# A change to a kernel

A Trainium2 kernel in raw Bass. Each change is traced through the code before it is run; then its result is given, and at the end why.

## The inputs

From the reference program:

~~~python
D_MODEL = 2048
BATCH = 1
SEQ = 256
DEPTH = 1
GLA_W = 3 * D_MODEL // 8
MLSTM_W = 3 * D_MODEL // 8
SGU_W = D_MODEL - GLA_W - MLSTM_W
GLA_HEADS = 4
GLA_DV = GLA_W // GLA_HEADS
GLA_DK = GLA_DV // 2
GLA_GATE_RANK = 16
GLA_GATE_TAU = 16.0
MLSTM_HEADS = 4
MLSTM_DV = MLSTM_W // MLSTM_HEADS
MLSTM_DK = MLSTM_DV // 2
CONV_WIDTH = 4
SGU_GROUPS = 4
SGU_CH = SGU_W // SGU_GROUPS
SGU_BLOCK = 128
REC_CHUNK = 64
D_FF = -(-8 * D_MODEL // 768) * 256
EPS = 1e-6
kernel_name = "hymba_style_gla_mlstm_gmlp_hybrid"
_drawn_inputs = setup_inputs
def setup_inputs(seed: int = 0) -> dict:
    key = jax.random.key(seed)
    ks = jax.random.split(key, 20)
    L, D = DEPTH, D_MODEL
    nrm = lambda k, shape, scale: jax.random.normal(k, shape, jnp.float32) * scale
    p = sum(_proj_sizes())
    gk = GLA_HEADS * GLA_DK
    mk = MLSTM_HEADS * MLSTM_DK
    return {
        "x": nrm(ks[0], (BATCH, SEQ, D), 1.0),
        "norm_mix": 1.0 + nrm(ks[1], (L, D), 0.1),
        "w_in": nrm(ks[2], (L, D, p), D ** -0.5),
        "gla_a2": nrm(ks[3], (L, GLA_GATE_RANK, gk), GLA_GATE_RANK ** -0.5),
        "gla_ab": nrm(ks[4], (L, gk), 0.1),
        "gla_norm": 1.0 + nrm(ks[5], (L, GLA_W), 0.1),
        "ml_conv": nrm(ks[6], (L, CONV_WIDTH, 2 * mk), CONV_WIDTH ** -0.5),
        "ml_ib": nrm(ks[7], (L, MLSTM_HEADS), 0.1),
        "ml_fb": 3.0 + 3.0 * jax.random.uniform(ks[8], (L, MLSTM_HEADS), jnp.float32),
        "ml_norm": 1.0 + nrm(ks[9], (L, MLSTM_W), 0.1),
        "sgu_ln_g": 1.0 + nrm(ks[10], (L, SGU_W), 0.1),
        "sgu_ln_b": nrm(ks[11], (L, SGU_W), 0.1),
        "sgu_w": nrm(ks[12], (L, SGU_GROUPS, SGU_BLOCK, SGU_BLOCK), SGU_BLOCK ** -0.5),
        "sgu_b": 1.0 + nrm(ks[13], (L, SGU_GROUPS, SGU_BLOCK), 0.1),
        "w_out": nrm(ks[14], (L, D, D), D ** -0.5),
        "norm_ffn": 1.0 + nrm(ks[15], (L, D), 0.1),
        "w_gu": nrm(ks[16], (L, D, 2 * D_FF), D ** -0.5),
        "w_down": nrm(ks[17], (L, D_FF, D), D_FF ** -0.5),
        "norm_final": 1.0 + nrm(ks[18], (D,), 0.1),
    }
def setup_inputs(seed=0):
    import zlib
    import numpy as np
    out = dict(_drawn_inputs(seed))
    spreads = {}
    factors = {'gla_ab': 3.929, 'ml_ib': 64.0, 'sgu_ln_b': 2.737}
    for name, (base, spread) in spreads.items():
        noise = np.random.default_rng([zlib.crc32(name.encode()), seed]).standard_normal(out[name].shape)
        drawn = base * np.exp(spread * noise) if base else spread * noise
        out[name] = __import__('jax').numpy.asarray(drawn.astype(out[name].dtype))
    for name, factor in factors.items():
        out[name] = (out[name] * factor).astype(out[name].dtype)
    return out
~~~

## The kernel

This version passes the check below. Parts that the changes do not touch are left out, as marked.

~~~python
from contextlib import ExitStack
import concourse.bass as bass
from concourse import mybir
F32 = mybir.dt.float32
F32R = mybir.dt.float32r
I8 = mybir.dt.int8
ALU = mybir.AluOpType
ACT = mybir.ActivationFunctionType
AX_X = mybir.AxisListType.X
P = 128
D = 2048
T = 256
NB = T // P
# ... lines 14 to 20 left out
FF = 5632
EPS = 1e-6
KC = D // P
FC = FF // P
GW = 512
UC = 2
R = 4
# ... lines 28 to 32 left out
IN_GROUPS = [(GQ, GW, 0), (GW, GW, GW), (2048, 272, 2048), (1024, GW, 1024), (1536, GW, 1536),
# ... lines 34 to 36 left out
UPG = KC // UC
UPD = FC // UC
NG_IN, NG_OUT, NG_FF, NG_DN = len(IN_GROUPS), D // GW, FF // GW, D // GW
# ... lines 40 to 50 stand in the diff
AT_IF, AT_RAW, AT_AM, AT_MB = 66, 74, 78, 87
CONV_AT = [79, 84, 88, 93]
# ... lines 53 to 59 stand in the diff
LAST = 3
OUT_ORDER = [(n, k) for n in (0, 1) for k in MIX_A + MIX_C] + [(n, k) for n in (0, 1) for k in MIX_B] \
    + [(n, k) for n in (2, 3) for k in range(UPG)]
OUT_DONE = [U_OUT + max(i for i, (m, _k) in enumerate(OUT_ORDER) if m == n) + 1 for n in range(NG_OUT)]
SUMMED = 9
def down_order():
    out, q, v = [], U_DN, V_DN
    odd = [1, 3, 5, 7, 9, 11, 13, 15, 17, 19]
    for half in range(2):
        lead = odd[:2] if half == 0 else []
        between = odd[len(lead):len(lead) + SUMMED - 1]
        rest = sorted(set(range(UPD)) - set(range(0, 2 * SUMMED, 2)) - set(lead) - set(between))
        groups = [("pair", k) for k in lead]
        for i in range(SUMMED):
            groups.append(("seven", 2 * i))
            if i < SUMMED - 1:
                groups.append(("pair", between[i]))
        alone = (2, LAST)[half]
        groups += [("pair", k) for k in rest[:-alone]]
        groups += [("left", k) for k in rest[-alone:]] + [("right", k) for k in rest[-alone:]]
        for kind, k in groups:
# ... lines 81 to 86 left out
for _kind, _half, _k, _q, _v in DOWN:
    SLOT_OF[_q] = _v
    if _kind in ("pair", "seven"):
# ... lines 90 to 96 left out
def hybrid_layer(nc, x, norm_mix, w_in, gla_a2, gla_ab, gla_norm, ml_conv, ml_ib, ml_fb, ml_norm,
                 sgu_ln_g, sgu_ln_b, sgu_w, sgu_b, w_out, norm_ffn, w_gu, w_down, norm_final, out):
    ctx = ExitStack()
    with ctx:
# ... lines 101 to 103 left out
        def sem(name):
            if name not in sems:
                sems[name] = ctx.enter_context(nc.semaphore(name))
            return sems[name]
# ... lines 108 to 127 left out
        raw = sb("raw", [P, R, UC * GW], align=1024)
        w_hi = sb("w_hi", [P, R, UC * GW], F32R)
        w_lo = sb("w_lo", [P, R, UC * GW], F32R)
        wide = ExitStack()
        hT_hi = sb("hT_hi", [P, KC, T], F32R, wide)
        hT_lo = sb("hT_lo", [P, KC, T], F32R, wide)
# ... lines 134 to 138 left out
        x1 = sb("x1", [P, NB, D], where=resid)
        resid.close()
        ff_sum = sb("ff_sum", [P, 2, UC, GW])
        ff_hi = sb("ff_hi", [P, UC, 4, P], F32R)
        ff_lo = sb("ff_lo", [P, UC, 4, P], F32R)
# ... lines 144 to 164 left out
        actT_hi = sb("actT_hi", [P, FC, T], F32R, late, align=1024)
        actT_lo = sb("actT_lo", [P, FC, T], F32R, late, align=1024)
# ... lines 167 to 173 left out
        actT_lo32 = sb("actT_lo32", [P, FC, T], F32, plain, align=1024)
# ... lines 175 to 192 left out
        def a21(t, g0, g1):
            return t[:, 0:4 * SUMMED, :].rearrange("p (g c) t -> p g c t", c=4)[:, g0:g1, 0, P:2 * P]
        def summands(g0, g1):
# ... lines 196 to 201 stand in the diff
            return tok[:, b, GV:GV + GW]
        mraw = gwork[:, 0:2 * H * PAD].rearrange("p (g t) -> p g t", g=2 * H)
        cumf = cum[:, :, :].rearrange("p h t -> p (h t)")
        qTf = qT[:, :, :].rearrange("p h t -> p (h t)")
        kTf = kT[:, :, :].rearrange("p h t -> p (h t)")
        acc = ctx.enter_context(nc.psum_tensor("acc", [P, 4, GW], F32))
        mx = ctx.enter_context(nc.psum_tensor("mx", [P, 4, GW], F32))
        loaded = [sem(f"w_loaded{s}") for s in range(R)]
        hi_ready, lo_ready, unit_used = sem("w_hi_ready"), sem("w_lo_ready"), sem("unit_used")
        def weights(w, row0, c0, width):
            return w[row0:row0 + UC * P, bass.ds(c0, width)].rearrange("(k p) n -> p k n", p=P)
        block = ctx.enter_context(nc.Block())
        @block.sync
        def _(sp):
            def load(w, u, slot, row0, c0, width, first=False):
                if not first:
                    sp.wait_ge(lo_ready, u - R + 1)
                sp.dma_start(raw[:, slot, 0:UC * width].rearrange("p (k n) -> p k n", k=UC),
                             weights(w, row0, c0, width)).then_inc(loaded[slot], 16)
            def load_x(b, part):
                c0, width = X_PARTS[part]
                sp.dma_start(xin[:, b, c0:c0 + width],
                             x[b * P:(b + 1) * P, c0:c0 + width]).then_inc(sem(f"x_loaded{b}{part}"), 16)
            load_x(0, 0)
            sp.dma_start(rowsN[:, :], norm_mix.rearrange("(c p) -> c p", p=P)).then_inc(sem("norm_loaded"), 16)
            for u in range(U_OUT):
# ... lines 228 to 230 left out
                c0, width, _at = IN_GROUPS[u // UPG]
                if u == 0:
                    sp.dma_start(raw[:, 0, 0:GW], w_in[0:P, 0:GW]).then_inc(sem("w_first_upper"), 16)
                    sp.dma_start(raw[:, 0, GW:2 * GW], w_in[P:2 * P, 0:GW]).then_inc(loaded[0], 16)
                else:
                    load(w_in, u, u % R, (u % UPG) * UC * P, c0, width, first=u < R)
            u = U_OUT
            for n, k in OUT_ORDER:
                load(w_out, u, u % R, k * UC * P, n * GW, GW)
                u += 1
# ... lines 241 to 251 stand in the diff
                    else:
                        load_ff(j, k, i, kind == "up")
            def load_down(n, k, q):
                sp.wait_ge(lo_ready, SLOT_OF.get(q - R, V_DN + q - R - U_DN) + 1)
                sp.dma_start(raw[:, q % R, :].rearrange("p (k n) -> p k n", k=UC),
                             weights(w_down, k * UC * P, n * GW, GW)).then_inc(loaded[q % R], 16)
            for kind, half, k, q, _v in DOWN:
                if kind in ("pair", "seven"):
# ... lines 260 to 263 left out
            def store(b, q):
                sp.dma_start(out[b * P:(b + 1) * P, q * GW:(q + 1) * GW],
                             x1[:, b, q * GW:(q + 1) * GW]).then_inc(sem("y_stored"), 16)
            for q in range(2):
                sp.wait_ge(sem("y0_by_dve"), q + 1)
                store(0, q)
            for q in range(2):
                sp.wait_ge(sem("y0_by_act"), q + 1)
                store(0, 2 + q)
            sp.wait_ge(sem("y1_by_dve"), 1)
            store(1, 0)
            sp.wait_ge(sem("y1_by_act"), 1)
            store(1, 2)
            sp.wait_ge(sem("y1_by_dve"), 2)
            store(1, 1)
            sp.wait_ge(sem("y_stored"), 16 * 4 * NB)
        @block.gpsimd
        def _(pool):
# ... lines 282 to 343 left out
            rsqrt_mean(rs_h, ms_h, tot_h, D, EPS, sem("rs_h_ready"))
            pool.wait_ge(sem("residual_added"), 2 * NG_OUT)
            for b in range(NB):
# ... lines 347 to 352 stand in the diff
            pool.dma_start(nf_row[:, :], norm_final.partition_broadcast(P)).then_inc(sem("nf_loaded"), 16)
            for b in range(NB):
                pool.wait_ge(sem("ms_f_ready"), b + 1)
# ... lines 356 to 358 left out
        def _(act):
            act.dma_start(xin[:, 1, 0:X_PARTS[0][1]], x[P:2 * P, 0:X_PARTS[0][1]]).then_inc(sem("x_loaded10"), 16)
            act.wait_ge(sem("ident_ready"), 1)
            act.activation(stat[:, 88:89], ident[:, 0:1], ACT.Copy).then_inc(sem("table_warm"), 1)
            def high(u, slot, width, uses, fresh=False):
                act.wait_ge(loaded[slot], uses)
                if not fresh:
                    act.wait_ge(unit_used, u - R + 1)
                act.activation(w_hi[:, slot, 0:UC * width], raw[:, slot, 0:UC * width], ACT.Copy)\
                   .then_inc(hi_ready, 1)
            def transposed_high(bank, c, dst, scale, done):
                for i in range(2):
                    act.activation(dst[:, c + i, :], mx[:, bank, i * T:(i + 1) * T], ACT.Copy, scale=scale(c + i))\
# ... lines 372 to 375 left out
            def evacuate(g):
                _c0, width, at = IN_GROUPS[g]
                act.wait_ge(unit_used, (g + 1) * UPG)
# ... lines 379 to 412 left out
            for b in range(KC // 2):
                act.wait_ge(sem("xT_psum"), b + 1)
                transposed_high(b % 4, 2 * b, hT_hi, lambda c: cols[:, c:c + 1], sem("hT_hi_ready"))
                if b == 0:
                    act.wait_ge(sem("w_first_upper"), 16)
                    act.activation(w_hi[:, 0, 0:GW], raw[:, 0, 0:GW], ACT.Copy).then_inc(sem("w_first_hi"), 1)
# ... lines 419 to 422 left out
            for u in range(UPG, U_FF):
# ... lines 424 to 461 left out
                if u == AT_RAW + 4:
                    act.wait_ge(sem("ml_raw_psum"), 1)
                    act.wait_ge(sem("ml_pad"), 1)
                    act.activation(mraw[:, 0:H, 3:3 + T], mx[0:DK, 0:2, :].rearrange("p k (h t) -> p (k h) t", t=T),
                                   ACT.Copy).then_inc(sem("ml_q_raw"), 1)
# ... lines 467 to 498 left out
                if u == AT_O_B + 3:
                    act.wait_ge(sem("ml_o"), 1)
                    act.activation(den.rearrange("p (k h) -> p k h", h=2), mx[:, :, 2 * DV:2 * DV + 2], ACT.Copy)\
# ... lines 502 to 511 left out
            def gate_silu(used, gates_read=None):
                act.wait_ge(unit_used, used)
                if gates_read is not None:
                    act.wait_ge(sem("act_ready"), gates_read)
# ... lines 516 to 525 stand in the diff
                    if k == 3:
                        out_squares(NG_OUT - 1)
                    if k == 6:
                        out_high(NG_OUT - 1)
                    if k == 11:
                        act.wait_ge(sem("rs_h_ready"), 1)
                        gate_silu(U_FF + UPG)
# ... lines 533 to 552 stand in the diff
                        ff_high(j, i + 1, v + 1, GW)
# ... lines 554 to 566 stand in the diff
                               accum_out=ss_f[:, b * NG_DN + n:b * NG_DN + n + 1]).then_inc(sem("f_squared"), 1)
                act.wait_ge(sem("f_squared"), 2 * n + b + 1)
            def down_squares(n):
                for b in range(NB):
                    down_square(n, b)
            def down_high(v, q, c0=0):
                act.wait_ge(loaded[q % R], 16 * (q // R + 1))
                act.wait_ge(unit_used, v - R + 1)
                act.activation(w_hi[:, v % R, c0:UC * GW], raw[:, q % R, c0:UC * GW], ACT.Copy).then_inc(hi_ready, 1)
            def sum_high(v, src, made):
                act.wait_ge(sem("w_sums"), made)
                act.wait_ge(unit_used, v - R + 1)
                act.activation(w_hi[:, v % R, :], src[:, :, :].rearrange("p k n -> p (k n)"), ACT.Copy).then_inc(hi_ready, 1)
            def summand_high(g0, g1):
                act.wait_ge(unit_used, V_DN)
                act.wait_ge(sem("act_lo"), NG_FF - 1)
                for hi, _lo, s in summands(g0, g1):
                    act.activation(hi, s, ACT.Copy).then_inc(sem("s_hi_ready"), 1)
# ... lines 585 to 602 left out
            def scaled(b, q, done):
                y = x1[:, b, q * GW:(q + 1) * GW]
                act.activation(y, y, ACT.Copy, scale=rs_f[:, b:b + 1]).then_inc(done, 1)
# ... lines 606 to 617 left out
        def _(dve):
            chain = [0]
            def step(ins):
                chain[0] += 1
                ins.then_inc(sem("dve_chain"), 1)
            def settle():
                dve.wait_ge(sem("dve_chain"), chain[0])
            def low(u, slot, width):
                dve.wait_ge(hi_ready, u + 1)
                dve.tensor_tensor(w_lo[:, slot, 0:UC * width], raw[:, slot, 0:UC * width],
                                  w_hi[:, slot, 0:UC * width].bitcast(F32), ALU.subtract).then_inc(lo_ready, 1)
# ... lines 629 to 708 left out
            for u in range(UPG, U_FF):
# ... lines 710 to 792 left out
                if u in CONV_AT:
# ... lines 794 to 798 left out
                    for tap in range(1, 4):
                        for c, dst in pair:
                            dve.wait_ge(sem("dve_chain"), chain[0] - 1 if tap < 3 or c % 2 == 0 else chain[0])
                            w = cols96[:, H + 8 * tap + c:H + 8 * tap + c + 1]
                            ins = dve.scalar_tensor_tensor(out=dst, in0=mraw[:, c, tap:tap + T], scalar=w, in1=dst,
# ... lines 804 to 825 left out
                for at, buf, col, name in ((AT_V, gl_v, 0, "v"), (AT_U, gl_u, MQ, "u")):
                    for b in range(NB):
# ... lines 828 to 833 left out
                        if u == at + 4 + b:
                            dve.wait_ge(sem(f"gelu_tanh_{name}"), b + 1)
                            ins = dve.scalar_tensor_tensor(out=src, in0=buf(b), scalar=1.0, in1=src,
# ... lines 837 to 916 left out
            def activate_folded(groups, used):
                for b in range(NB):
                    if b == 0:
                        dve.wait_ge(sem("up_block0"), groups)
                        dve.wait_ge(sem("up_folded"), groups * 2)
                    else:
                        dve.wait_ge(unit_used, used)
                    dve.tensor_tensor(up_part(b), acc[:, 2 + b, :], up_part(b), ALU.add).then_inc(sem("up_whole"), 1)
                    if b == 0:
                        dve.wait_ge(sem("gate_used"), groups * 2 + 2)
                        dve.wait_ge(sem("actT_psum"), groups)
                    dve.wait_ge(sem("up_whole"), groups * 2 + (b - 1))
                    dve.scalar_tensor_tensor(out=act_tok[:, b, :], in0=up_part(b), scalar=rs_h[:, b:b + 1],
                                             in1=gate_s[:, b, :], op0=ALU.mult, op1=ALU.mult)\
                       .then_inc(sem("act_ready"), 1)
            def activate(used, gates_done):
                dve.wait_ge(unit_used, used)
                dve.wait_ge(sem("gate_used"), gates_done)
                for b in range(NB):
# ... lines 936 to 961 stand in the diff
                dve.wait_ge(sem("x1T_psum"), NG_OUT)
                dve.wait_ge(sem("h2T_lo_ready"), KC)
                full = ff_sum[:, 0, :, :].rearrange("p k n -> p (k n)")
                tiles = full.rearrange("p (k c b n) -> p k c b n", k=UC, c=2, b=NB)
                a11, a21_, a12_, a22_ = (tiles[:, :, c, b, :] for c in range(2) for b in range(NB))
                s1, s3, s2, s4 = (ff_sum[:, 1, :, :].rearrange("p k (s n) -> p k s n", s=4)[:, :, i, :] for i in range(4))
                step(dve.tensor_tensor(full, hT_hi[:, 0:4, :].rearrange("p c t -> p (c t)").bitcast(F32),
                                       hT_lo[:, 0:4, :].rearrange("p c t -> p (c t)").bitcast(F32), ALU.add))
                settle()
                dve.tensor_tensor(s1, a21_, a22_, ALU.add).then_inc(sem("ff_sums_made"), 1)
                dve.tensor_tensor(s3, a11, a21_, ALU.subtract).then_inc(sem("ff_sums_made"), 1)
                dve.wait_ge(sem("ff_sums_made"), 1)
# ... lines 974 to 984 stand in the diff
                    low(U_FF + k, k % R, GW)
                    if k == 3:
                        out_add(NG_OUT - 1)
# ... lines 988 to 990 left out
                        dve.tensor_reduce(out=tot_h, in_=ss_h.rearrange("p (b n) -> p b n", b=NB), axis=AX_X,
                                          op=ALU.add).then_inc(sem("tot_h_ready"), 1)
                    if k == 11:
# ... lines 994 to 1045 stand in the diff
                        ff_sum_low(j, 0, v + 2)
                        ff_sum_low(j, 1, v + 3)
                    if kind == "gate" and k == 4:
# ... lines 1049 to 1069 stand in the diff
                else:
                    dve.wait_ge(unit_used, used)
                dst = x1[:, b, n * GW:(n + 1) * GW]
                dve.tensor_tensor(dst, acc[:, 2 * (n % 2) + b, :], dst, ALU.add).then_inc(sem("residual_added"), 1)
# ... lines 1074 to 1079 left out
            def down_low(v, q, c0=0):
                dve.wait_ge(hi_ready, v + 1)
                dve.tensor_tensor(w_lo[:, v % R, c0:UC * GW], raw[:, q % R, c0:UC * GW],
                                  w_hi[:, v % R, c0:UC * GW].bitcast(F32), ALU.subtract).then_inc(lo_ready, 1)
            def sum_low(v, src):
                dve.wait_ge(hi_ready, v + 1)
                dve.tensor_tensor(w_lo[:, v % R, :], src[:, :, :].rearrange("p k n -> p (k n)"),
                                  w_hi[:, v % R, :].bitcast(F32), ALU.subtract).then_inc(lo_ready, 1)
            def weight_sums(q, made, earlier):
                a = q % R
                if earlier is None:
                    dve.wait_ge(sem("act_ready"), 2 * NG_FF)
                else:
                    dve.wait_ge(lo_ready, earlier + 4)
                dve.wait_ge(loaded[a], 16 * (q // R + 1))
                dve.wait_ge(loaded[a + 1], 16 * (q // R + 1))
                dve.tensor_tensor(gate_s[:, :, :], raw[:, a + 1, :].rearrange("p (k n) -> p k n", k=UC),
                                  raw[:, a:a + 2, 0:GW], ALU.subtract).then_inc(sem("w_sums"), 1)
                dve.wait_ge(sem("actT_psum"), NG_FF)
                dve.wait_ge(sem("w_sums"), made - 1)
# ... lines 1100 to 1103 left out
            def summand_low(batch):
                for i, (hi, lo, s) in enumerate(summands(*SPLIT[batch])):
                    dve.wait_ge(sem("s_hi_ready"), 3 * batch + i + 1)
                    dve.tensor_tensor(lo, s, hi.bitcast(F32), ALU.subtract).then_inc(sem("s_lo_ready"), 1)
# ... lines 1108 to 1110 left out
            def fold_banks(half, used):
                p1, p5, p6, p7 = (mx[:, i, :] for i in range(4))
                x, t6, t7 = folded_parts(half)
                dve.wait_ge(unit_used, used)
                dve.wait_ge(sem("x1_back"), 16 * NB)
# ... lines 1116 to 1186 left out
        def _(pe):
# ... lines 1188 to 1203 left out
            def opening_unit(u):
                slot, tbs = u % R, [slice(b * P, (b + 1) * P) for b in range(NB)]
# ... lines 1206 to 1428 left out
            def act_transposed(ready, banks_read=None):
                pe.wait_ge(sem("act_ready"), ready)
                if banks_read is not None:
                    pe.wait_ge(sem("act_lo"), banks_read)
                for i in range(4):
                    for b in range(NB):
                        ins = transpose(mx[:, i // 2, (i % 2) * T + b * P:(i % 2) * T + (b + 1) * P],
                                        act_tok[:, b, i * P:(i + 1) * P], P)
                ins.then_inc(sem("actT_psum"), 1)
            def first_gate_up():
                for k in range(2 * UPG):
                    if k == 0:
                        pe.wait_ge(sem("residual_added"), 2 * (NG_OUT - 1))
                    if k == UPG:
                        pe.wait_ge(sem("residual_added"), 2 * NG_OUT)
                    if k < UPG:
                        pe.wait_ge(sem("h2T_lo_ready"), UC * (k + 1))
                    unit(U_FF + k, k % R, GW, hT_hi, hT_lo, UC * (k % UPG), 2 * (k // UPG), k % UPG == 0, k % UPG == UPG - 1)
                    if k == 2:
                        x1_transposed(NG_OUT - 1)
            def ff_product(o, a, w, first, last):
                pe.matmul(o, a[0], w[0], start=first, stop=False)
                pe.matmul(o, a[0], w[1], start=False, stop=False)
# ... lines 1452 to 1482 stand in the diff
                ins.then_inc(unit_used, 1)
# ... lines 1484 to 1502 stand in the diff
                opened.add((half, bank))
                o = (acc if bank < 4 else mx)[:, bank % 4, :]
                pe.matmul(o, a[0], w[0], start=first, stop=False)
                pe.matmul(o, a[0], w[1], start=False, stop=False)
                return pe.matmul(o, a[1], w[0], start=False, stop=last)
            def down_unit(v, k, half, right, last):
                pe.wait_ge(lo_ready, v + 1)
                for b in range(NB):
                    for i in range(UC):
                        a = [t[:, UC * k + i, b * P:(b + 1) * P] for t in (actT_hi, actT_lo)]
                        w = [t[:, v % R, i * GW:(i + 1) * GW] for t in (w_hi, w_lo)]
                        ins = product(2 * right + b, a, w, half, last and i == UC - 1)
                ins.then_inc(unit_used, 1)
            def down_seven(v, k, half, last, first):
                g = k // 2
                s1, s3 = ((s_hi[:, g, i, :], s_lo[:, g, i, :]) for i in range(2))
                s2, s4 = ((s_hi[:, g, 2 + i, :], t[:, 4 * g, P:2 * P]) for i, t in enumerate((actT_hi, actT_lo)))
                a11, a12_, a22_ = ((actT_hi[:, c, tb], actT_lo[:, c, tb])
# ... lines 1521 to 1523 left out
                pe.wait_ge(lo_ready, v + 1)
                if first:
                    pe.wait_ge(sem("act_lo"), NG_FF)
# ... lines 1527 to 1532 left out
                product(0, a12_, w(v, 1), half, False).then_inc(unit_used, 1)
                pe.wait_ge(lo_ready, v + 2)
                if first and half == 1:
                    pe.wait_ge(sem("residual_added"), 2 * NG_OUT + 3)
                product(2, s4, w(v + 1, 1), half, False).then_inc(unit_used, 1)
                pe.wait_ge(lo_ready, v + 3)
                product(5, s1, w(v + 2, 0), half, last)
                product(7, s3, w(v + 2, 1), half, last).then_inc(unit_used, 1)
                pe.wait_ge(lo_ready, v + 4)
                product(6, s2, w(v + 3, 0), half, last)
                product(1, a22_, w(v + 3, 1), half, False).then_inc(unit_used, 1)
            pe.wait_ge(sem("act_lo"), NG_FF - 1)
            pe.wait_ge(sem("gate_used"), 2 * NG_FF)
            for i, (kind, half, k, q, v) in enumerate(DOWN):
# ... lines 1547 to 1549 left out
                if kind in ("pair", "left"):
                    if half == 0 and k >= UPD - 2:
                        pe.wait_ge(sem("act_lo"), NG_FF)
                    down_unit(v, k, half, 0, final)
                if kind == "pair":
                    if i == 0:
                        pe.wait_ge(sem("act_ready"), 2 * NG_FF)
# ... lines 1557 to 1591 left out
~~~

## The check

Each version is built for the chip and then run in the instruction-level simulator with its race detector on. The run must end, and the outputs must be finite and agree with the reference within bounds. A version can fail by a data race, a semaphore race, a deadlock, NaN or inf, wrong values, a read of memory that it has not written, or a refusal by the build. The simulator fills memory that was never written with NaN and refuses most reads of bytes that still belong to an earlier tile.

## Change 1, to the kernel above

~~~diff
--- before.py
+++ after.py
@@ -40,11 +40,22 @@
 U_OUT = NG_IN * UPG
 U_FF = U_OUT + NG_OUT * UPG
 U_DN = U_FF + NG_FF * 2 * UPG
-FF_ORDER = [("gate", 2, 0, 0), ("gate", 3, 1, 1), ("gate", 4, 2, 2), ("gate", 5, 3, 3), ("seven", 0, 4, 4),
-            ("gate", 6, 6, 8), ("gate", 7, 7, 9), ("seven", 1, 8, 10)] + [("up", k, 8 + k, 12 + k) for k in range(2, UPG)]
-FF_SLOTS = 20
+FF_SUMMED = 3
+FF_ORDER = [("gate", 3, 0, 0), ("gate", 4, 1, 1), ("gate", 5, 4, 2), ("seven", 0, 2, 3), ("gate", 6, 5, 7), ("gate", 7, 8, 8),
+            ("seven", 1, 6, 9), ("up", 3, 9, 13), ("seven", 2, 10, 14)] + [("up", k, 8 + k, 14 + k) for k in range(4, UPG)]
+FF_SLOTS = 22
 FF_BASE = U_FF + 2 * UPG - FF_SLOTS
-FF_SLOT_OF = [-4, -3, -2, -1] + [v + d for kind, _k, _i, v in FF_ORDER for d in ((0, 1) if kind == "seven" else (0,))]
+SEVEN_END = {k: v + 4 for kind, k, _i, v in FF_ORDER if kind == "seven"}
+FF_SLOT_OF = {i - R: i - R for i in range(R)}
+for _kind, _k, _i, _v in FF_ORDER:
+    FF_SLOT_OF[_i] = _v
+    if _kind == "seven":
+        FF_SLOT_OF[_i + 1] = _v + 1
+def lin(j, m, c=0):
+    p, o = j
+    return o * m + c if p is None else p * (2 * m) + (o * m + c)
+def ring(j, v):
+    return (v + 2 * ((j[1] - 1) % 2)) % R
 V_DN = FF_BASE + FF_SLOTS * NG_FF
 MIX_A, MIX_C, MIX_B = [0, 1, 2], [6, 7], [3, 4, 5]
 LEVEL_AT, AT_O_A, AT_OT_A = 38, 70, 82
@@ -53,7 +64,7 @@
 AT_V, AT_U, AT_LN, AT_MIXED, AT_OT_C = 76, 87, (83, 85), 88, 93
 AT_TANH, AT_SC, AT_O_B, AT_OT_B, AT_MO = 95, 96, 99, 103, 100
 MIXED_A, MIXED_C, MIXED_B = 6, 10, 16
-WARM, WARM_X, WARM_W = 5, 1, 2
+WARM, WARM_X, WARM_W = 5, 1, 4
 X_PARTS = [(0, 256), (256, 256), (512, 512), (1024, 512), (1536, 512)]
 X_AHEAD = {1: (1,), 2: (2,), 4: (3, 4)}
 X_AT = {0: 0, 1: 1, 2: 2, 4: 3, 6: 4}
@@ -196,6 +207,7 @@
             return ((s_hi[:, g0:g1, 0:2, :], s_lo[:, g0:g1, :, :], s_32[:, g0:g1, :, :]),
                     (s_hi[:, g0:g1, 2, :], a21(actT_hi, g0, g1), a21(actT_hi32, g0, g1)),
                     (s_hi[:, g0:g1, 3, :], a21(actT_lo, g0, g1), a21(actT_lo32, g0, g1)))
+        third_hi, third_lo, third_32 = (t[:, FC - 4:FC - 2, :] for t in (actT_hi, actT_lo, actT_lo32))
         def gl_u(b):
             return tok[:, b, GG:GG + GW]
         def gl_v(b):
@@ -241,11 +253,11 @@
             for k in range(2 * UPG):
                 load(w_gu, U_FF + k, k % R, (k % UPG) * UC * P, FF if k >= UPG else 0, GW)
             def load_ff(j, k, i, up):
-                sp.wait_ge(lo_ready, j * FF_SLOTS + (FF_BASE + FF_SLOT_OF[i] + 1))
+                sp.wait_ge(lo_ready, j * FF_SLOTS + (FF_BASE + FF_SLOT_OF[i - R] + 1))
                 sp.dma_start(raw[:, i % R, :].rearrange("p (k n) -> p k n", k=UC),
                              weights(w_gu, k * UC * P, j * GW + (FF if up else 0), GW)).then_inc(loaded[i % R], 16)
             for j in range(1, NG_FF):
-                for kind, k, i, _v in FF_ORDER:
+                for kind, k, i, _v in sorted(FF_ORDER, key=lambda entry: entry[2]):
                     if kind == "seven":
                         load_ff(j, k, i, False)
                         load_ff(j, k, i + 1, True)
@@ -347,6 +359,7 @@
                 pool.dma_start(x1_kept[b * P:(b + 1) * P, :], x1[:, b, :]).then_inc(sem("x1_stored"), 16)
             pool.wait_ge(unit_used, V_DN)
             pool.wait_ge(sem("gate_used"), 2 * NG_FF)
+            pool.wait_ge(sem("up_folded"), 2 * (NG_FF - 1))
             pool.wait_ge(sem("x1_stored"), 16 * NB)
             for b in range(NB):
                 pool.dma_start(x1[:, b, :], x1_kept[b * P:(b + 1) * P, :]).then_inc(sem("x1_back"), 16)
@@ -516,10 +529,13 @@
                 for b in range(NB):
                     act.activation(gate_s[:, b, :], acc[:, b, :], ACT.Silu, scale=rs_h[:, b:b + 1])\
                        .then_inc(sem("gate_used"), 1)
-            def act_high(groups, c):
+            def act_high(groups, c, kept=None):
                 act.wait_ge(sem("actT_psum"), groups)
                 act.activation(actT_hi[:, bass.ds(c, 4), :].rearrange("p c t -> p (c t)"),
                                mx[:, 0:2, :].rearrange("p k n -> p (k n)"), ACT.Copy).then_inc(sem("act_hi"), 1)
+                if kept is not None:
+                    act.activation(actT_lo32[:, bass.ds(kept, 1), P:2 * P].rearrange("p c t -> p (c t)"), mx[:, 0, P:2 * P],
+                                   ACT.Copy).then_inc(sem("a21_kept"), 1)
             def first_gate_up():
                 for k in range(2 * UPG):
                     high(U_FF + k, k % R, GW, 16 * ((U_FF + k) // R + 1))
@@ -533,20 +549,23 @@
                 act.wait_ge(sem("ff_sums_made"), 4)
                 act.activation(ff_hi[:, :, :, :].rearrange("p k s n -> p (k s n)"),
                                ff_sum[:, 1, :, :].rearrange("p k n -> p (k n)"), ACT.Copy).then_inc(sem("ff_hi_ready"), 1)
+                act.wait_ge(sem("ff_sums_made"), 8)
+                act.activation(third_hi.rearrange("p c t -> p (c t)"), third_32.rearrange("p c t -> p (c t)"), ACT.Copy)\
+                   .then_inc(sem("ff_hi_ready"), 1)
             def ff_high(j, i, v, c0=0):
-                act.wait_ge(loaded[i % R], j * (16 * 2 * UPG // R) + 16 * ((U_FF + i) // R + 1))
-                act.wait_ge(unit_used, j * FF_SLOTS + (FF_BASE + v - R + 1))
-                act.activation(w_hi[:, v % R, c0:UC * GW], raw[:, i % R, c0:UC * GW], ACT.Copy).then_inc(hi_ready, 1)
+                act.wait_ge(loaded[i % R], lin(j, 16 * 2 * UPG // R, 16 * ((U_FF + i) // R + 1)))
+                act.wait_ge(unit_used, lin(j, FF_SLOTS, FF_BASE + v - R + 1))
+                act.activation(w_hi[:, ring(j, v), c0:UC * GW], raw[:, i % R, c0:UC * GW], ACT.Copy).then_inc(hi_ready, 1)
             def ff_sum_high(j, d, v, made):
-                act.wait_ge(sem("ff_w_sums"), j * 4 + (made - 4))
-                act.wait_ge(unit_used, j * FF_SLOTS + (FF_BASE + v - R + 1))
-                act.activation(w_hi[:, v % R, :], ff_sum[:, d, :, :].rearrange("p k n -> p (k n)"), ACT.Copy)\
+                act.wait_ge(sem("ff_w_sums"), lin(j, 2 * FF_SUMMED, made - 2 * FF_SUMMED))
+                act.wait_ge(unit_used, lin(j, FF_SLOTS, FF_BASE + v - R + 1))
+                act.activation(w_hi[:, ring(j, v), :], ff_sum[:, d, :, :].rearrange("p k n -> p (k n)"), ACT.Copy)\
                    .then_inc(hi_ready, 1)
-            def gate_up(j):
+            def gate_up(j, summed=True):
                 for kind, k, i, v in FF_ORDER:
-                    if kind == "up" and k == 4:
-                        act.wait_ge(unit_used, j * FF_SLOTS + (FF_BASE + 12))
-                        act.wait_ge(lo_ready, j * FF_SLOTS + (FF_BASE + 13))
+                    if kind == "up" and k == 7:
+                        act.wait_ge(unit_used, lin(j, FF_SLOTS, FF_BASE + SEVEN_END[2]))
+                        act.wait_ge(lo_ready, lin(j, FF_SLOTS, FF_BASE + SEVEN_END[2]))
                         act.activation(ff_sum[:, 0, 0, :], mx[:, 2, :], ACT.Copy).then_inc(sem("p1_kept"), 1)
                     ff_high(j, i, v)
                     if kind == "seven":
@@ -554,13 +573,15 @@
                         ff_sum_high(j, 0, v + 2, 2 * k + 1)
                         ff_sum_high(j, 1, v + 3, 2 * k + 2)
                     if kind == "gate" and k == 5:
-                        act_high(j, j * 4 - 4)
-                    if kind == "up" and k == 6:
-                        act.wait_ge(sem("gate_folded"), j * 2)
-                        gate_silu(j * FF_SLOTS + (FF_BASE + 14), j * 2)
+                        act_high(lin(j, 1), lin(j, 4, -4), lin(j, 4, -4) if summed else None)
+                act.wait_ge(sem("gate_folded"), lin(j, 2))
+                gate_silu(lin(j, FF_SLOTS, FF_BASE + SEVEN_END[2]), lin(j, 2))
             first_gate_up()
-            with act.Fori(1, NG_FF) as j:
-                gate_up(j)
+            gate_up((None, 1))
+            with act.Fori(1, NG_FF // 2) as p:
+                gate_up((p, 0))
+                gate_up((p, 1))
+            gate_up((None, NG_FF - 1), summed=False)
             def down_square(n, b):
                 act.wait_ge(sem("residual_added"), 2 * NG_OUT + 2 * n + b + 1)
                 act.activation(junk_f[:, 0:GW], x1[:, b, n * GW:(n + 1) * GW], ACT.Square,
@@ -936,26 +957,33 @@
                     dve.scalar_tensor_tensor(out=act_tok[:, b, :], in0=acc[:, 2 + b, :], scalar=rs_h[:, b:b + 1],
                                              in1=gate_s[:, b, :], op0=ALU.mult, op1=ALU.mult)\
                        .then_inc(sem("act_ready"), 1)
-            def act_low(groups, c, summed=False):
+            def act_low(groups, c):
                 dve.wait_ge(sem("act_hi"), groups)
                 d = bass.ds(c, 4)
                 dve.tensor_tensor(actT_lo[:, d, :].rearrange("p c t -> p (c t)"), mx[:, 0:2, :].rearrange("p k n -> p (k n)"),
                                   actT_hi[:, d, :].rearrange("p c t -> p (c t)").bitcast(F32), ALU.subtract)\
-                   .then_inc(sem("act_lo_made" if summed else "act_lo"), 1)
+                   .then_inc(sem("act_lo"), 1)
             def act_sums(j, g):
-                a11, a12_, a21_, a22_ = (mx[:, 0, c * P:(c + 1) * P] for c in (0, 2, 1, 3))
+                dve.wait_ge(sem("act_hi"), lin(j, 1))
+                dve.wait_ge(sem("a21_kept"), lin(j, 1))
+                d = bass.ds(lin(j, 4, -3), 3)
+                dve.tensor_tensor(actT_lo[:, d, :].rearrange("p c t -> p (c t)"),
+                                  mx[:, 0:2, :].rearrange("p k n -> p (k n)")[:, T:4 * T],
+                                  actT_hi[:, d, :].rearrange("p c t -> p (c t)").bitcast(F32), ALU.subtract)\
+                   .then_inc(sem("act_lo_made"), 1)
+                c = bass.ds(lin(j, 4, -4), 1)
+                dve.tensor_tensor(actT_lo[:, c, 0:P].rearrange("p c t -> p (c t)"), mx[:, 0, 0:P],
+                                  actT_hi[:, c, 0:P].rearrange("p c t -> p (c t)").bitcast(F32), ALU.subtract)\
+                   .then_inc(sem("act_lo_made"), 1)
+                a11, a12_, a22_ = (mx[:, 0, c * P:(c + 1) * P] for c in (0, 2, 3))
                 s1, s3 = (s_32[:, g, i, :].rearrange("p g n -> p (g n)") for i in range(2))
-                c = bass.ds(j * 4 - 4, 1)
                 s2, s4 = (t[:, c, P:2 * P].rearrange("p c t -> p (c t)") for t in (actT_hi32, actT_lo32))
-                dve.wait_ge(sem("act_lo_made"), j)
-                dve.tensor_copy(s4, a21_).then_inc(sem("a21_kept"), 1)
-                dve.wait_ge(sem("a21_kept"), j)
                 dve.tensor_tensor(s1, a22_, s4, ALU.add).then_inc(sem("s1_made"), 1)
                 dve.tensor_tensor(s3, a11, s4, ALU.subtract).then_inc(sem("s3_made"), 1)
-                dve.wait_ge(sem("s1_made"), j)
+                dve.wait_ge(sem("s1_made"), lin(j, 1))
                 dve.scalar_tensor_tensor(out=s2, in0=a11, scalar=-1.0, in1=s1, op0=ALU.mult, op1=ALU.add).then_inc(sem("s2_made"), 1)
-                dve.wait_ge(sem("s2_made"), j)
-                dve.wait_ge(sem("s3_made"), j)
+                dve.wait_ge(sem("s2_made"), lin(j, 1))
+                dve.wait_ge(sem("s3_made"), lin(j, 1))
                 dve.tensor_tensor(s4, a12_, s2, ALU.subtract).then_inc(sem("act_lo"), 1)
             def ff_summands():
                 dve.wait_ge(sem("x1_stored"), 16 * NB)
@@ -974,11 +1002,29 @@
                 dve.tensor_tensor(s2, s1, a11, ALU.subtract).then_inc(sem("ff_sums_made"), 1)
                 dve.wait_ge(sem("ff_sums_made"), 3)
                 dve.tensor_tensor(s4, a12_, s2, ALU.subtract).then_inc(sem("ff_sums_made"), 1)
+            def third_summands():
+                full = actT_lo32[:, FC - 2:FC, :]
+                a11, a21_, a12_, a22_ = (full[:, c, b * P:(b + 1) * P] for c in range(2) for b in range(NB))
+                s1, s3, s2, s4 = (third_32[:, i // 2, (i % 2) * P:(i % 2 + 1) * P] for i in range(4))
+                step(dve.tensor_tensor(full.rearrange("p c t -> p (c t)"),
+                                       hT_hi[:, 4:6, :].rearrange("p c t -> p (c t)").bitcast(F32),
+                                       hT_lo[:, 4:6, :].rearrange("p c t -> p (c t)").bitcast(F32), ALU.add))
+                settle()
+                dve.tensor_tensor(s1, a21_, a22_, ALU.add).then_inc(sem("ff_sums_made"), 1)
+                dve.tensor_tensor(s3, a11, a21_, ALU.subtract).then_inc(sem("ff_sums_made"), 1)
+                dve.wait_ge(sem("ff_sums_made"), 5)
+                dve.tensor_tensor(s2, s1, a11, ALU.subtract).then_inc(sem("ff_sums_made"), 1)
+                dve.wait_ge(sem("ff_sums_made"), 7)
+                dve.tensor_tensor(s4, a12_, s2, ALU.subtract).then_inc(sem("ff_sums_made"), 1)
             def ff_summands_low():
                 dve.wait_ge(sem("ff_hi_ready"), 1)
                 flat = ff_hi[:, :, :, :].rearrange("p k s n -> p (k s n)").bitcast(F32)
                 dve.tensor_tensor(ff_lo[:, :, :, :].rearrange("p k s n -> p (k s n)"),
                                   ff_sum[:, 1, :, :].rearrange("p k n -> p (k n)"), flat, ALU.subtract)\
+                   .then_inc(sem("ff_lo_ready"), 1)
+                dve.wait_ge(sem("ff_hi_ready"), 2)
+                dve.tensor_tensor(third_lo.rearrange("p c t -> p (c t)"), third_32.rearrange("p c t -> p (c t)"),
+                                  third_hi.rearrange("p c t -> p (c t)").bitcast(F32), ALU.subtract)\
                    .then_inc(sem("ff_lo_ready"), 1)
             def first_gate_up():
                 for k in range(2 * UPG):
@@ -994,52 +1040,59 @@
                         dve.wait_ge(sem("rs_h_ready"), 1)
                     if k == 13:
                         ff_summands()
+                        third_summands()
                 ff_summands_low()
             def ff_low(j, i, v, c0=0):
-                dve.wait_ge(hi_ready, j * FF_SLOTS + (FF_BASE + v + 1))
-                dve.tensor_tensor(w_lo[:, v % R, c0:UC * GW], raw[:, i % R, c0:UC * GW],
-                                  w_hi[:, v % R, c0:UC * GW].bitcast(F32), ALU.subtract).then_inc(lo_ready, 1)
+                dve.wait_ge(hi_ready, lin(j, FF_SLOTS, FF_BASE + v + 1))
+                dve.tensor_tensor(w_lo[:, ring(j, v), c0:UC * GW], raw[:, i % R, c0:UC * GW],
+                                  w_hi[:, ring(j, v), c0:UC * GW].bitcast(F32), ALU.subtract).then_inc(lo_ready, 1)
             def ff_sum_low(j, d, v):
-                dve.wait_ge(hi_ready, j * FF_SLOTS + (FF_BASE + v + 1))
-                dve.tensor_tensor(w_lo[:, v % R, :], ff_sum[:, d, :, :].rearrange("p k n -> p (k n)"),
-                                  w_hi[:, v % R, :].bitcast(F32), ALU.subtract).then_inc(lo_ready, 1)
+                dve.wait_ge(hi_ready, lin(j, FF_SLOTS, FF_BASE + v + 1))
+                dve.tensor_tensor(w_lo[:, ring(j, v), :], ff_sum[:, d, :, :].rearrange("p k n -> p (k n)"),
+                                  w_hi[:, ring(j, v), :].bitcast(F32), ALU.subtract).then_inc(lo_ready, 1)
             def ff_weight_sums(j, i, k, opening=False):
                 a = i % R
                 for slot in range(2):
-                    dve.wait_ge(loaded[a + slot], j * (16 * 2 * UPG // R) + 16 * ((U_FF + i) // R + 1))
-                if k == 1:
-                    dve.wait_ge(lo_ready, j * FF_SLOTS + (FF_BASE + 8))
+                    dve.wait_ge(loaded[a + slot], lin(j, 16 * 2 * UPG // R, 16 * ((U_FF + i) // R + 1)))
+                if k > 0:
+                    dve.wait_ge(lo_ready, lin(j, FF_SLOTS, FF_BASE + SEVEN_END[k - 1]))
                 elif opening:
-                    dve.wait_ge(sem("ff_lo_ready"), 1)
+                    dve.wait_ge(sem("ff_lo_ready"), 2)
                 else:
-                    dve.wait_ge(sem("gate_folded"), j * 2 - 2)
-                    dve.wait_ge(sem("up_folded"), j * 2 - 2)
+                    dve.wait_ge(sem("gate_folded"), lin(j, 2, -2))
+                    dve.wait_ge(sem("up_folded"), lin(j, 2, -2))
                 dve.tensor_tensor(ff_sum[:, 0, :, :], raw[:, a + 1, :].rearrange("p (k n) -> p k n", k=UC),
                                   raw[:, a:a + 2, 0:GW], ALU.subtract).then_inc(sem("ff_w_sums"), 1)
-                dve.wait_ge(sem("ff_w_sums"), j * 4 + (2 * k - 3))
+                dve.wait_ge(sem("ff_w_sums"), lin(j, 2 * FF_SUMMED, 2 * (k - FF_SUMMED) + 1))
                 dve.tensor_tensor(ff_sum[:, 1, 0, :], raw[:, a + 1, GW:2 * GW], ff_sum[:, 0, 0, :], ALU.subtract)\
                    .then_inc(sem("ff_t2"), 1)
-                dve.wait_ge(sem("ff_t2"), j * 2 + (k - 1))
+                dve.wait_ge(sem("ff_t2"), lin(j, FF_SUMMED, k - FF_SUMMED + 1))
                 dve.tensor_tensor(ff_sum[:, 1, 1, :], raw[:, a, GW:2 * GW], ff_sum[:, 1, 0, :], ALU.subtract)\
                    .then_inc(sem("ff_w_sums"), 1)
             p1, t6, t7 = (ff_sum[:, i // 2, i % 2, :] for i in range(3))
             def fold_gate(j):
-                dve.wait_ge(unit_used, j * FF_SLOTS + (FF_BASE + 14))
-                dve.wait_ge(sem("p1_kept"), j)
+                dve.wait_ge(unit_used, lin(j, FF_SLOTS, FF_BASE + SEVEN_END[2]))
+                dve.wait_ge(sem("p1_kept"), lin(j, 1))
                 dve.tensor_tensor(t6, mx[:, 3, :], p1, ALU.add).then_inc(sem("t6_made"), 1)
                 dve.tensor_tensor(acc[:, 0, :], acc[:, 0, :], p1, ALU.add).then_inc(sem("gate_folded"), 1)
-                dve.wait_ge(sem("t6_made"), j)
+                dve.wait_ge(sem("t6_made"), lin(j, 1))
                 dve.tensor_tensor(t7, mx[:, 1, :], t6, ALU.add).then_inc(sem("t7_made"), 1)
-                dve.wait_ge(sem("t7_made"), j)
+                dve.wait_ge(sem("t7_made"), lin(j, 1))
                 dve.tensor_tensor(acc[:, 1, :], acc[:, 1, :], t7, ALU.add).then_inc(sem("gate_folded"), 1)
             def fold_up(j):
-                dve.wait_ge(sem("act_ready"), j * 2)
+                dve.wait_ge(sem("act_ready"), lin(j, 2))
                 dve.tensor_tensor(up_part(0), mx[:, 0, :], t6, ALU.add).then_inc(sem("up_folded"), 1)
                 dve.tensor_tensor(up_part(1), mx[:, 0, :], t7, ALU.add).then_inc(sem("up_folded"), 1)
             def gate_up(j, opening=False, summed=True):
                 for kind, k, i, v in FF_ORDER:
                     if kind == "seven":
                         ff_weight_sums(j, i, k, opening)
+                        if k == 0 and summed:
+                            act_sums(j, bass.ds(lin(j, 1, -1), 1))
+                        elif k == 0:
+                            act_low(lin(j, 1), lin(j, 4, -4))
+                    if kind == "up" and k == 6:
+                        fold_gate(j)
                     ff_low(j, i, v)
                     if kind == "seven":
                         ff_low(j, i + 1, v + 1, GW)
@@ -1049,21 +1102,15 @@
                         if opening:
                             activate(FF_SLOTS + FF_BASE, 2)
                         else:
-                            activate_folded(j - 1, j * FF_SLOTS + FF_BASE)
-                    if kind == "gate" and k == 5:
-                        act_low(j, j * 4 - 4, summed)
-                        if summed:
-                            act_sums(j, bass.ds(j - 1, 1))
-                    if kind == "up":
-                        if k == 5:
-                            fold_gate(j)
-                        if k == 6:
-                            fold_up(j)
+                            activate_folded(lin(j, 1, -1), lin(j, FF_SLOTS, FF_BASE))
+                    if kind == "up" and k == 7:
+                        fold_up(j)
             first_gate_up()
-            gate_up(1, True)
-            with dve.Fori(2, SUMMED + 1) as j:
-                gate_up(j)
-            gate_up(SUMMED + 1, summed=False)
+            gate_up((None, 1), True)
+            with dve.Fori(1, NG_FF // 2) as p:
+                gate_up((p, 0))
+                gate_up((p, 1))
+            gate_up((None, NG_FF - 1), summed=False)
             def down_add(n, b, used):
                 if n == NG_DN - 1 and b == 0:
                     dve.wait_ge(sem("last_block0"), 1)
@@ -1452,31 +1499,35 @@
                 return pe.matmul(o, a[1], w[0], start=False, stop=last)
             def ff_seven(j, k, v):
                 def w(d, i):
-                    return tuple(t[:, (v + d) % R, i * GW:(i + 1) * GW] for t in (w_hi, w_lo))
-                s1, s3, s2, s4 = ((ff_hi[:, k, i, :], ff_lo[:, k, i, :]) for i in range(4))
+                    return tuple(t[:, ring(j, v + d), i * GW:(i + 1) * GW] for t in (w_hi, w_lo))
+                if k < 2:
+                    s1, s3, s2, s4 = ((ff_hi[:, k, i, :], ff_lo[:, k, i, :]) for i in range(4))
+                else:
+                    s1, s3, s2, s4 = (tuple(t[:, i // 2, (i % 2) * P:(i % 2 + 1) * P] for t in (third_hi, third_lo))
+                                      for i in range(4))
                 a11, a12_, a22_ = ((hT_hi[:, c, tb], hT_lo[:, c, tb])
                                    for c, tb in ((2 * k, slice(0, P)), (2 * k + 1, slice(0, P)), (2 * k + 1, slice(P, 2 * P))))
-                first, last = k == 0, k == 1
-                pe.wait_ge(lo_ready, j * FF_SLOTS + (FF_BASE + v + 1))
+                first, last = k == 0, k == FF_SUMMED - 1
+                pe.wait_ge(lo_ready, lin(j, FF_SLOTS, FF_BASE + v + 1))
                 ff_product(mx[:, 2, :], a11, w(0, 0), first, last)
                 ff_product(acc[:, 0, :], a12_, w(0, 1), False, last).then_inc(unit_used, 1)
-                pe.wait_ge(lo_ready, j * FF_SLOTS + (FF_BASE + v + 2))
+                pe.wait_ge(lo_ready, lin(j, FF_SLOTS, FF_BASE + v + 2))
                 ff_product(acc[:, 2, :], s4, w(1, 1), first, False).then_inc(unit_used, 1)
-                pe.wait_ge(lo_ready, j * FF_SLOTS + (FF_BASE + v + 3))
+                pe.wait_ge(lo_ready, lin(j, FF_SLOTS, FF_BASE + v + 3))
                 if k == 0:
-                    pe.wait_ge(sem("act_lo"), j)
+                    pe.wait_ge(sem("act_lo"), lin(j, 1))
                 ff_product(mx[:, 0, :], s1, w(2, 0), first, last)
                 ff_product(mx[:, 1, :], s3, w(2, 1), first, last).then_inc(unit_used, 1)
-                pe.wait_ge(lo_ready, j * FF_SLOTS + (FF_BASE + v + 4))
+                pe.wait_ge(lo_ready, lin(j, FF_SLOTS, FF_BASE + v + 4))
                 ff_product(mx[:, 3, :], s2, w(3, 0), first, last)
                 ff_product(acc[:, 1, :], a22_, w(3, 1), False, last).then_inc(unit_used, 1)
             def ff_unit(j, k, v, up):
-                pe.wait_ge(lo_ready, j * FF_SLOTS + (FF_BASE + v + 1))
+                pe.wait_ge(lo_ready, lin(j, FF_SLOTS, FF_BASE + v + 1))
                 for b in range(NB):
                     for c in range(UC):
                         a = [t[:, UC * k + c, b * P:(b + 1) * P] for t in (hT_hi, hT_lo)]
-                        w = [t[:, v % R, c * GW:(c + 1) * GW] for t in (w_hi, w_lo)]
-                        ins = ff_product(acc[:, 2 * up + b, :], a, w, (not up or b == 1) and k == 2 and c == 0,
+                        w = [t[:, ring(j, v), c * GW:(c + 1) * GW] for t in (w_hi, w_lo)]
+                        ins = ff_product(acc[:, 2 * up + b, :], a, w, (not up or b == 1) and k == FF_SUMMED and c == 0,
                                          up and k == UPG - 1 and c == UC - 1)
                     if up and k == UPG - 1 and b == 0:
                         ins.then_inc(sem("up_block0"), 1)
@@ -1484,19 +1535,21 @@
             def gate_up(j, opening=False):
                 for kind, k, _i, v in FF_ORDER:
                     if v == 0:
-                        pe.wait_ge(sem("gate_used"), j * 2)
+                        pe.wait_ge(sem("gate_used"), lin(j, 2))
                     if kind == "seven":
                         if opening and k == 0:
-                            pe.wait_ge(sem("ff_lo_ready"), 1)
+                            pe.wait_ge(sem("ff_lo_ready"), 2)
                         ff_seven(j, k, v)
                     else:
                         ff_unit(j, k, v, kind == "up")
                     if v == 0:
-                        act_transposed(j * 2, None if opening else j - 1)
+                        act_transposed(lin(j, 2), None if opening else lin(j, 1, -1))
             first_gate_up()
-            gate_up(1, True)
-            with pe.Fori(2, NG_FF) as j:
-                gate_up(j)
+            gate_up((None, 1), True)
+            with pe.Fori(1, NG_FF // 2) as p:
+                gate_up((p, 0))
+                gate_up((p, 1))
+            gate_up((None, NG_FF - 1))
             opened = set()
             def product(bank, a, w, half, last):
                 first = (half, bank) not in opened
~~~

### Trace

1. Hunks in order.
 - Constants: three summed k-pairs, `FF_ORDER`, `FF_SLOTS = 22`, `SEVEN_END`, a dict `FF_SLOT_OF`, `lin`, `ring`.
 - `WARM_W` goes from 2 to 4.
 - `third_hi/lo/32` become views of actT chunks 40 and 41.
 - SP: `load_ff` wait and load order.
 - Pool: a wait on `up_folded` before the x1 reload.
 - ACT: `act_high` keeps a21 in `actT_lo32`; a third conversion; `lin`/`ring` counts; `p1_kept` at up 7; silu at group end; Fori by pairs.
 - DVE: `act_sums` split in three; `third_summands`; moved folds and activation sums; counts.
 - PE: third seven, flags, counts, Fori by pairs.

2. Group indices. NG_FF = 11. `lin((None,1),m,c)` is m+c, and `lin((p,o),m,c)` is m(2p+o)+c. `Fori(1, 5)` gives p = 1..4, hence j = 2..9; j = 1 and j = 10 stand outside. ACT, DVE and PE each cover 1..10 once, and SP does so with `range(1, NG_FF)`.

3. Ring slots. Global slot is FF_BASE+22j+v with FF_BASE = U_FF-6, and U_FF is a multiple of 8. For j = 1 the residue is v; for j = 2 it is v+2; for j = 9, v; for j = 10, v+2. `ring` gives offset 0 for o = 1, and 2 for (p,0) and for (None,10). V_DN = U_FF+236, residue 0, so the down phase's `v % R` continues the ring.

4. Are v and i complete? v: gates 3,4,5 at 0,1,2; seven0 3–6; gates 6,7 at 7,8; seven1 9–12; up3 13; seven2 14–17; ups 4–7 at 18–21. PE increments `unit_used` 10 times by units and 12 times by sevens, 22 in all. i covers 0–15 once; the sevens use 2/3, 6/7, 10/11, all in raw slots 2 and 3, so `raw[:, a:a+2]` stays in range.

5. Raw reuse. The load for i waits for the low of i-4: i = 0..3 wait on v = -4..-1, which are the previous ups with i = 12..15 (for j = 1, first-group units 12..15). i = 4 waits v0; 5, v1; 6, v3; 7, v4; 8, v2; 9, v7; 10, v9; 11, v10; 12, v8; 13, v13; 14, v14; 15, v15. Could load order block? Gate 7 (v8) needs i = 8, queued behind 6 and 7, which need v3 and v4, both before v8. Seven2 (v14) needs 10 and 11, freed by v9 and v10. No cycle. Weight sums precede `ff_low` on VectorE, which the Trainium skill (TensorE page) calls strict FIFO, so the low's increment also follows their raw reads. `loaded` grows by 64 a group, which is `16 * 2 * UPG // R`.

6. Weight sums. `ff_w_sums` rises 6 a group: j=1,k=0 waits 1, k=2 waits 5; ACT waits 1,2 through 5,6. `ff_t2` waits `3j+k-2`: 1 for j=1,k=0. ff_sum is overwritten at k>0 only after `lo_ready` reaches 7 or 13 of the group, which covers the earlier sums' highs and lows. At k=0 the prior folds are waited for (`2j-2`), or `ff_lo_ready` 2 for the opening.

7. Third summands. VectorE adds hT chunks 4 and 5 into actT_lo32 chunks 42–43, after `ff_summands` waited `h2T_lo_ready` KC, then `settle()`. s1, s3, s2, s4 raise `ff_sums_made` to 5..8; the wait at 5 precedes s2 and at 7 precedes s4. ACT waits 8 before writing `third_hi`, and VectorE waits `ff_hi_ready` 2 before `third_lo`. The order s1,s3,s2,s4 matches PE's `i // 2, (i % 2) * P` tuple. PE waits `ff_lo_ready` 2 in the opening. Written before read.

8. Does anything overwrite chunks 40–43 while `third_*` live? `act_high` at j = 10 covers 36..39. Chunk group 40 waits for the eleventh transposition, which on PE follows group 10's matmuls. Which earlier tensors share that memory, and where `up_part` lies, is in left-out lines. By VectorE's k = 13, ACT had seen `unit_used` U_FF+10, so the output projection is over.

9. a21. ACT copies mx bank 0 columns P:2P into actT_lo32 chunk 4j-4 and raises `a21_kept`. VectorE waits `act_hi` j and `a21_kept` j, so ACT is off banks 0 and 1 before VectorE reads them. Chunks 4j-3..4j-1 take mx columns T:4T, 768 elements for 3×256. Then `actT_lo[:, c, 0:P]` is written, so the kept half survives. s1 and s3 read s4; s2 waits s1; the final s4 write waits `s2_made` and `s3_made`. s2 lands on actT_hi's a21 half, which no earlier low still needs. Each operation has at most one PSUM tensor. `act_lo` rises once a group on the last, in-order instruction; j = 10 takes the plain `act_low`. PE's wait `act_lo >= j` stands before bank 0 is rewritten.

10. Deadlock around that move? ACT's `act_high` follows high v2 and needs the transpose after unit v0, which needs `act_ready` 2j. VectorE produces that after low v1, needing only the previous group's `unit_used` and silu. VectorE's `act_sums` then comes before low v3. This order advances.

11. PSUM groups. acc 0/1 start at gate 3, c = 0, and stop in seven2, after gate 7. acc 2 starts in seven0's s4 product, after PE's `act_transposed` waited `act_ready` 2j, hence after activation read it. acc 3 starts at up 3. mx banks start at k=0 and stop at k=2. The starts fall before every accumulation into those banks.

12. Folds. At up 6 VectorE has issued lows through v19, so ACT's waits for 18 used and 18 low at up 7 can be met; ACT's own high v20 needs `unit_used` 17 only. p1 goes to ff_sum[0,0] after its lows. VectorE waits `p1_kept`, reads mx 3 and 1 after 18 units, and PE meanwhile writes acc 2/3 only. Silu waits `gate_folded` 2j and `act_ready` 2j. `fold_up` reads mx 0; the next transposition there follows activation, which waits `up_folded`. No bank meets two engines.

13. Silu at the group's end comes before ACT's next high; its waits need no later high. j = 10 gives `gate_used` 22. The printed lines place x1 `where=resid`, closed just before ff_sum; if ff_sum reuses those bytes, fold_up's reads of t6/t7 must end first, and `up_folded` 20 is exactly group 10's count.

14. `WARM_W`'s use is left out, so nothing is concluded from it.

15. Weighing: no count disagreed. The riskiest new access is the third summands parked in chunks 40–43, ordered for PE by `pe.wait_ge(sem("ff_lo_ready"), 2)`; the remaining doubt is unseen aliasing of those chunks and `WARM_W`. The forecast is a pass.

Verdict before the run: it passes the check (chance of passing: 82 in 100).

### Result

The version passed the check. It also gave the right result on a Trainium2 chip.

## Why change 1 passed

A near version failed with a data race:

~~~text
RaceCondition: Single-core race (core 0)
WRITE(x1) without proper synchronization with prior op READ(ff_sum) which is DVE instruction #855, but this WRITE is only synchronized with DVE instructions through #854. The current op is SDMA packets on SWDGE queue 0 (qPoolDynamic) engines 0,1,2,3,4,5,6,7,8,9,10,11,12,13,14,15 (#16 on engine 0).
Prior Instruction I-3894 : DVE TensorTensor wait:S[act_ready]>=20 out=[dt.float32@up_s_set:[[1024, 128], [1, 512]]] in=[dt.float32@mx_set:[[2048, 128], [1, 512]], dt.float32@ff_sum_set+512:[[2048, 128], [1, 512]]] op=AluOpType.add  update:S[up_folded]++1
[cut]
~~~

From that version to this one:

~~~diff
--- before.py
+++ after.py
@@ -360,4 +360,5 @@
             pool.wait_ge(unit_used, V_DN)
             pool.wait_ge(sem("gate_used"), 2 * NG_FF)
+            pool.wait_ge(sem("up_folded"), 2 * (NG_FF - 1))
             pool.wait_ge(sem("x1_stored"), 16 * NB)
             for b in range(NB):
~~~

The easiest break was Pool's reload of `x1`, whose bytes the message shows overlapping `ff_sum`. The old code called `fold_up(j)` at up 6, before the low of up 7. PE needs that low before it counts its last unit, so `pool.wait_ge(unit_used, V_DN)` also covered the fold. The new code calls it under `if kind == "up" and k == 7:`, after that low; `unit_used` can reach `V_DN` with the fold still unissued. `gate_used` 22 does not cover it either: the silu needs `gate_folded` and `act_ready`, not `up_folded`.

The near version lacked only `pool.wait_ge(sem("up_folded"), 2 * (NG_FF - 1))`. Its message names a write of x1 on qPoolDynamic against I-3894, which waits `act_ready` 20, reads mx and `ff_sum_set+512` and raises `up_folded`: the first fold of group 10, since `t6` is `ff_sum[:, 0, 1, :]`. Synchronization through #854 stops one short, likely at the low of up 7. Two folds a group over ten groups make 20, the count waited for, so the t7 fold is covered too.

The rule, from the code and the message: a DMA overwriting shared bytes that another engine's compute instruction reads last must, with no barrier between, wait on the last reader's own increment, or on a count that cannot be reached before that read is complete, as `unit_used` was in the old order.

The trace in hindsight. The forecast was right. Step 13 decided it: it linked the reload to `fold_up`'s reads of t6/t7 and found `up_folded` 20 to be group 10's count, which recounts correctly. It did not say that moving the fold past up 7's low is what strips `unit_used` of its cover, and step 15 ranked the third summands as riskier. No step's conclusion is false. Step 10's "only" is too narrow: `activate_folded` also waits on `up_block0`, `up_folded` and `actT_psum`, but with counts of the previous group, so its order still advances. Step 13's "if ff_sum reuses those bytes" is settled by the message: it does. Steps 8 and 14 rested on left-out lines, for the aliasing of chunks 40–43 and for `WARM_W`; the simulator pass settles both for the check, and the chip run gave the right result.

To carry over. When a last read of a shared buffer moves behind the instruction whose count a later DMA waits on, check that the DMA also waits on that read's own increment, with the final group's count.
